# A change to a kernel

A Trainium2 kernel in raw Bass. Each change is traced through the code before it is run; then its result is given, and at the end why.

## The inputs

From the reference program:

~~~python
D_MODEL = 1024
BATCH = 1
SEQ = 512
DEPTH = 1
DEC_BATCH = 8
DEC_SEQ = 16
PAST_LEN = 256
CHUNK = 64
D_A = 512
A_GROUPS = 4
A_GROUP_DIM = D_A // A_GROUPS
GMLP_CHUNK = 128
D_B = 512
B_HEADS = 8
B_HEAD_DIM = D_B // B_HEADS
CONV_WIDTH = 4
LRU_C = 8.0
D_IN = 2 * D_A + 2 * D_B
D_MIX = D_A + D_B
PEER_HEADS = 8
N_KEYS = 128
N_EXPERTS = N_KEYS * N_KEYS
D_KEY = 256
D_HALF = D_KEY // 2
PEER_TOPK = 16
PEER_BLOCK = 128
EPS = 1e-6
kernel_name = "hybrid_gmlp_rglru_peer_stream_step"
_drawn_inputs = setup_inputs
def setup_inputs(seed: int = 0) -> dict:
    key = jax.random.key(seed)
    ks = jax.random.split(key, 32)
    f32 = jnp.float32
    nrm = lambda k, shape, s: jax.random.normal(k, shape, f32) * s
    gain = lambda k, shape: 1.0 + 0.01 * jax.random.normal(k, shape, f32)
    a0 = jax.random.uniform(ks[13], (DEPTH, D_B), f32, 0.9, 0.999) ** (1.0 / LRU_C)
    lam = jnp.log(a0) - jnp.log1p(-a0)
    return {
        "x_prompt": jax.random.normal(ks[0], (BATCH, SEQ, D_MODEL), f32),
        "x_sample": jax.random.normal(ks[1], (DEC_BATCH, DEC_SEQ, D_MODEL), f32),
        "state_conv": jax.random.normal(ks[2], (DEPTH, DEC_BATCH, CONV_WIDTH - 1, D_B), f32),
        "state_lru": 0.5 * jax.random.normal(ks[3], (DEPTH, DEC_BATCH, D_B), f32),
        "g_mix": gain(ks[4], (DEPTH, D_MODEL)),
        "w_in": nrm(ks[5], (DEPTH, D_MODEL, D_IN), D_MODEL ** -0.5),
        "g_v": gain(ks[6], (DEPTH, D_A)),
        "w_s": nrm(ks[7], (DEPTH, A_GROUPS, GMLP_CHUNK, GMLP_CHUNK), GMLP_CHUNK ** -0.5),
        "b_s": 1.0 + 0.1 * jax.random.normal(ks[8], (DEPTH, A_GROUPS, GMLP_CHUNK), f32),
        "conv_w": nrm(ks[9], (DEPTH, CONV_WIDTH, D_B), CONV_WIDTH ** -0.5),
        "conv_b": nrm(ks[10], (DEPTH, D_B), 0.02),
        "w_a": nrm(ks[11], (DEPTH, B_HEADS, B_HEAD_DIM, B_HEAD_DIM), B_HEAD_DIM ** -0.5),
        "b_a": nrm(ks[12], (DEPTH, D_B), 0.02),
        "w_i": nrm(ks[14], (DEPTH, B_HEADS, B_HEAD_DIM, B_HEAD_DIM), B_HEAD_DIM ** -0.5),
        "b_i": nrm(ks[15], (DEPTH, D_B), 0.02),
        "lam": lam,
        "g_out_a": gain(ks[16], (DEPTH, D_A)),
        "g_out_b": gain(ks[17], (DEPTH, D_B)),
        "w_out": nrm(ks[18], (DEPTH, D_MIX, D_MODEL), D_MIX ** -0.5),
        "g_ffn": gain(ks[19], (DEPTH, D_MODEL)),
        "w_q": nrm(ks[20], (DEPTH, D_MODEL, PEER_HEADS * D_KEY), D_MODEL ** -0.5),
        "k_sub1": nrm(ks[21], (DEPTH, N_KEYS, D_HALF), D_HALF ** -0.5),
        "k_sub2": nrm(ks[22], (DEPTH, N_KEYS, D_HALF), D_HALF ** -0.5),
        "u_tab": nrm(ks[23], (DEPTH, N_EXPERTS, D_MODEL), D_MODEL ** -0.5),
        "v_tab": nrm(ks[24], (DEPTH, N_EXPERTS, D_MODEL), PEER_HEADS ** -0.5),
        "g_final": gain(ks[25], (D_MODEL,)),
    }
def setup_inputs(seed=0):
    import zlib
    import numpy as np
    out = dict(_drawn_inputs(seed))
    spreads = {}
    factors = {'g_mix': 10.779,
     'g_v': 30.24,
     'b_a': 7.835,
     'b_i': 6.561,
     'g_out_a': 30.649,
     'g_out_b': 31.888,
     'g_ffn': 25.224,
     'g_final': 174.883,
     'conv_b': 3.157}
    for name, (base, spread) in spreads.items():
        noise = np.random.default_rng([zlib.crc32(name.encode()), seed]).standard_normal(out[name].shape)
        drawn = base * np.exp(spread * noise) if base else spread * noise
        out[name] = __import__('jax').numpy.asarray(drawn.astype(out[name].dtype))
    for name, factor in factors.items():
        out[name] = (out[name] * factor).astype(out[name].dtype)
    return out
~~~

## The kernel

This version passes the check below. Parts that the changes do not touch are left out, as marked.

~~~python
from contextlib import ExitStack
import concourse.bass as bass
from concourse import mybir
F32 = mybir.dt.float32
I32 = mybir.dt.int32
U32 = mybir.dt.uint32
ALU = mybir.AluOpType
ACT = mybir.ActivationFunctionType
AX_X = mybir.AxisListType.X
P = 128
D = 1024
DC = D // P
DH = 512
HC = DH // P
GROUPS = 4
TILES = 5
NB, NT = 8, 16
TAPS = 4
HIST = TAPS - 1
SEGS = NT + HIST
HEADS = 8
TOPK = 16
SLOTS = HEADS * TOPK
PAIRS = SLOTS // 2
RING = 6
DIAGS = 4
PW = 512
WBUFS = 3
EPS = 1e-6
LOWEST = -3.0e38
LRU_C = 8.0
NORMS = 9
FRONTS = [(0,), (1, 2), (3, 4)]
FRONT_OF = {t: f for f, ts in enumerate(FRONTS) for t in ts}
ROUNDS = [4, 8, 8]
ROUND_BASE = [0, 4, 12, 20]
OUT_BASE = [0, 2, 6, 10]
X_PLACE = [0, 1, 2, 3, 0]
IDX_PLACE = [0, 2, 3, 0, 1]
SPARSE = [0, 3, 4]
DENSE = (1, 2)
DTOK = len(DENSE) * P
BLOCKS = 64
VRING = 5
BATCH = 8
BATCHES = DTOK // BATCH
H2_TILES = [0, 2, 3, 4]
LAST = [0, 3, 1, 2, 4]
BANK = [dict(xb=0, gate=2, r=1, i=3, v=0, u=2, spat=1, ya=3, ssq=3),
        dict(xb=0, gate=2, r=0, i=0, v=2, u=0, spat=2, ya=0, ssq=1),
        dict(xb=0, gate=2, r=0, i=0, v=2, u=0, spat=2, ya=0, ssq=1)]
def out_bank(f, h, j):
    return 2 * h if f == 0 else 2 * (1 - j)
STEPS = 33
XB, GATE, VV, UU, OUT0, OUT1, WQ0 = 0, 1, 2, 3, 4, 5, 6
PIECES = 10
PIECE_START = {4: XB, 6: GATE, 10: VV, 13: UU, 20: OUT0, 24: OUT1}
PIECE_END = {5: XB, 7: GATE, 11: VV, 14: UU, 23: OUT0, 25: OUT1}
def rounds_steps(f):
    return 5 * (ROUNDS[f] - 1) + 10
def weave():
    order = [("I", 0, p) for p in range(STEPS)]
    for x in range(10):
        order.append(("II", 0, x))
        if x < 4:
            order.append(("I", 1, x))
# ... lines 67 to 138 left out
ORDER = weave()
def by_vector(s):
    t, k = divmod(s, SLOTS)
    if t == 0:
        return k < SLOTS // 2 and k % 2 == 1
    return k >= SLOTS // 2 or (t == 2 and k % 5 in (1, 3))
WHOLE = len(SPARSE) * SLOTS
ON_PE = [sum(not by_vector(k) for k in range(s + 1)) for s in range(WHOLE)]
ON_DVE = [s + 1 - ON_PE[s] for s in range(WHOLE)]
GATHERS = [("whole" if item[0] == "dot" else "u", item[1]) for item in ORDER if item[0] in ("dot", "udot")]
def ring_places():
    place, lay, begun, at = {}, {}, {}, 0
    for g in GATHERS:
        n = 2 if g[0] == "whole" else 1
        assert at % n == 0
        begun[at] = begun.get(at, 0) + 1
        place[g] = (at, begun[at], lay.get(at + n - 1))
        for h in range(at, at + n):
            lay[h] = g
        at = (at + n) % (2 * RING)
    return place
PLACE = ring_places()
def piece_edges():
    first, done = [], {}
# ... lines 163 to 184 left out
FIRST_USE, DONE_AT = piece_edges()
PARKED = WBUFS + RING // 2
def buffers():
    place, held, fills = {}, {}, [0] * PARKED
    for n, piece in enumerate(FIRST_USE):
        b = n if n < PARKED else min(range(WBUFS), key=lambda k: DONE_AT[held[k]])
        fills[b] += 1
        place[piece] = (b, fills[b], held.get(b))
        held[b] = piece
    return place
BUFFER = buffers()
COLS = {}
# ... lines 197 to 201 left out
NCOLS = _at
class Steps:
    def __init__(self, eng, own, held):
        self.eng, self.own, self.held = eng, own, held
        self.count, self.last = 0, None
    def after(self):
        if self.last is not None:
            self.eng.wait_ge(*self.last)
    def need(self, product):
        self.eng.wait_ge(*product)
        self.eng.sem_inc(self.held, 1)
    def step(self, ins):
        self.count += 1
        ins.then_inc(self.own, 1)
        self.last = (self.own, self.count)
        return self.last
    def gives(self, ins, sem, value):
        ins.then_inc(sem, 1)
        self.last = (sem, value)
        return self.last
def hybrid_layer(nc, x_all, cols, conv_state, lru_state, w_in, w_out, w_q, ws_t, w_a, w_i, keys_t, rows, experts,
                 y_all, v_rows, state_sample, state_prompt):
    with ExitStack() as ctx:
        def sb(name, shape, dt=F32):
            return ctx.enter_context(nc.sbuf_tensor(name, [P] + shape, dt))
        def sem(name):
            return ctx.enter_context(nc.semaphore(name))
        ring = sb("ring", [RING, 2 * D])
        arena = sb("arena", [25616])
        def part(a, n):
            return arena[:, a:a + n]
# ... lines 233 to 240 left out
        tmpA = part(21520, 2048).rearrange("p (j n) -> p j n", j=2)
        tmpB = part(23568, 2048).rearrange("p (j n) -> p j n", j=2)
        cm = part(0, BLOCKS * DTOK).rearrange("p (i t) -> p i t", i=BLOCKS)
        vring = part(16384, VRING * D).rearrange("p (r n) -> p r n", r=VRING)
        hot2 = part(16384, 2048).rearrange("p (b k n) -> p b k n", b=2, k=BATCH)
        hot1 = part(18432, 1024).rearrange("p (b k n) -> p b k n", b=2, k=BATCH)
        qall = part(21520, 4096).rearrange("p (r n) -> p r n", r=HEADS)
        xt = sb("xt", [4, D])
        h2 = sb("h2", [D])
        pick = sb("pick", [D])
        junk = sb("junk", [D], mybir.dt.bfloat16)
        qT = sb("qT", [3 * DTOK])
        idT = qT[:].rearrange("p (q t) -> p q t", q=3)
        g_ffn = sb("g_ffn", [D])
        g_fin = sb("g_fin", [D])
        g_v = sb("g_v", [DH])
        ws = sb("ws", [GROUPS, P])
        wab = sb("wab", [HC, P])
        wib = sb("wib", [HC, P])
        keys = sb("keys", [2, P])
        ident = sb("ident", [P])
        ones = sb("ones", [2])
        ids = sb("ids", [DTOK], I32)
        iota = sb("iota", [P])
        par = sb("par", [NCOLS])
        lamc = sb("lamc", [HC])
        lt = sb("lt", [6, HC])
        carry = sb("carry", [HC, NB])
        cin = sb("cin", [HC, NB])
        last_s = sb("last_s", [HC, NB * (HIST + 1)])
        last_p = sb("last_p", [HC, NB * (HIST + 1)])
        ssq = sb("ssq", [5, 2])
        rms = sb("rms", [5, 2])
        rs = sb("rs", [5, 2])
        rs_ffn = sb("rs_ffn", [TILES])
        eps = sb("eps", [1])
        yrms = sb("yrms", [TILES, 4])
        vals = sb("vals", [2, 2, TOPK])
        idx8 = sb("idx8", [2, 2, TOPK], U32)
        best = sb("best", [2, TOPK])
        sel = sb("sel", [2, TOPK], U32)
        selu = sb("selu", [2, 2, TOPK], U32)
        e12 = sb("e12", [2, 2, TOPK])
        nmax = sb("nmax", [2])
        gexp = sb("gexp", [2, TOPK])
        gsum = sb("gsum", [2, 2])
        gc = sb("gc", [4, SLOTS])
        idc = sb("idc", [4, SLOTS], I32)
        eid = sb("eid", [2, TOPK])
        zd = sb("zd", [DTOK])
        zt = sb("zt", [8])
        ge = sb("ge", [8])
        coef = sb("coef", [8])
        diag = sb("diag", [DIAGS, P])
        srow = pick[:, 0:2 * P].rearrange("p (e k) -> p e k", e=2)
        cand = pick[:, 0:512].rearrange("p (h k) -> p h k", h=2)
        left = pick[:, 512:1024].rearrange("p (h k) -> p h k", h=2)
        eqm = pick[:].rearrange("p (k a) -> p k a", a=TOPK)
        ws_s = pick[:, 0:GROUPS * P].rearrange("p (g n) -> p g n", g=GROUPS)
        accY = ctx.enter_context(nc.psum_tensor("accY", [P, 2, 512], F32))
        pb = ctx.enter_context(nc.psum_tensor("pb", [P, 4, 512], F32))
        pq = ctx.enter_context(nc.psum_tensor("pq", [P, 512], F32))
        psc = ctx.enter_context(nc.psum_tensor("psc", [P, 512], F32))
        pflat = pb[:].rearrange("p a b -> p (a b)")
        par_in = sem("par_in")
        rows_in = sem("rows_in")
        gv_in = sem("gv_in")
        ws_in = sem("ws_in")
        wsp_in = sem("wsp_in")
        wab_in = sem("wab_in")
        st_in = sem("st_in")
        x_in = [sem(f"x_in{t}") for t in range(TILES)]
        piece_in = [sem(f"piece_in{b}") for b in range(PARKED)]
        eps_set = sem("eps_set")
        pool_set = sem("pool_set")
        dve_set = sem("dve_set")
        act_set = sem("act_set")
        dve_step = sem("dve_step")
        dve_held = sem("dve_held")
        pool_held = sem("pool_held")
        squares = sem("squares")
        h_done = sem("h_done")
        turned = sem("turned")
        hTa_done = sem("hTa_done")
        hTv_done = sem("hTv_done")
        piece_done = sem("piece_done")
        copied = sem("copied")
        tapped = sem("tapped")
        gelus = sem("gelus")
        v_done = sem("v_done")
        spat_done = sem("spat_done")
        ya_done = sem("ya_done")
        yaT_done = sem("yaT_done")
        xc_done = sem("xc_done")
        gates_done = sem("gates_done")
        sig_done = sem("sig_done")
        exps_done = sem("exps_done")
        decay_done = sem("decay_done")
        growth_done = sem("growth_done")
# ... lines 340 to 383 left out
        def col(name, j=0, n=1):
            a = COLS[name][0] + j
            return par[:, a:a + n]
# ... lines 387 to 390 left out
        def piece_rows(k):
            if k >= WQ0:
                return w_q_v[:, :, (k - WQ0) * PW:(k - WQ0 + 1) * PW]
            if k >= OUT0:
                return w_out_v[:, :, (k - OUT0) * PW:(k - OUT0 + 1) * PW]
            a = {XB: 2 * PW, GATE: 3 * PW, VV: PW, UU: 0}[k]
            return w_in_v[:, :, a:a + PW]
        def piece_place(f, k):
            b = BUFFER[f, k][0]
            if b < WBUFS:
                return wbuf[:, b]
            r = 2 * (b - WBUFS)
            return ring[:, r:r + 2].rearrange("p r n -> p (r n)").rearrange("p (c n) -> p c n", c=DC)
        def width(f):
            return P * len(FRONTS[f])
        def chan(t, f):
            w = width(f)
            return t[:, 0:HC * w].rearrange("p (m t) -> p m t", m=HC)
# ... lines 409 to 411 left out
        def r_t(f):
            return flatA[:, 0:HC * width(f)]
        def i_t(f):
            return flatA[:, 2 * DH:2 * DH + HC * width(f)]
        def th(f):
            return flatB[:, 0:HC * width(f)]
        def a_t(f):
            return flatB[:, 2 * DH:2 * DH + HC * width(f)]
        def tap(m, k, f):
            if f == 0:
                return xbuf[:, m, 0:NB * SEGS].rearrange("p (b s) -> p b s", b=NB)[:, :, k:k + NT]
            return xbuf[:, m, k:k + 2 * P]
        def xc_of(m, f):
            w = width(f)
            o = xc[:, m * w:(m + 1) * w]
            return o.rearrange("p (b s) -> p b s", b=NB) if f == 0 else o
        def freed(eng, g):
            kind, s = g
            if kind == "u":
                eng.wait_ge(udots, s + 1)
            elif by_vector(s):
                eng.wait_ge(vadds, ON_DVE[s])
            else:
                eng.wait_ge(vdone, ON_PE[s])
        def half(g):
            at = PLACE[g][0]
            return ring[:, at // 2, at % 2 * D:at % 2 * D + D]
        @block.sync
        def _(sp):
            def load_x(t):
                if t == 4:
                    sp.wait_ge(y_out[0], 16)
                sp.dma_start(xt[:, X_PLACE[t]], x_all[t * P:(t + 1) * P, :]).then_inc(x_in[t], 16)
# ... lines 445 to 478 left out
        def _(pool):
# ... lines 480 to 482 left out
            nc.gpsimd.affine_select(out=ident[:], in_=ident[:], compare_op=ALU.not_equal, fill=1.0, base=0,
                                    pattern=[[-1, P]], channel_multiplier=1).then_inc(pool_set, 1)
            nc.gpsimd.iota(ids[:, 0:P], [[1, P]], 0, 0).then_inc(pool_set, 1)
            nc.gpsimd.memset(ones[:], 1.0).then_inc(pool_set, 1)
            nc.gpsimd.memset(ws_s, 0.0).then_inc(pool_set, 1)
# ... lines 488 to 491 left out
            for b in range(NB):
                pool.dma_start(ws_s[b * NT:(b + 1) * NT, :, b * NT:(b + 1) * NT],
                               ws_t[0:NT, :, 0:NT]).then_inc(ws_in, 16)
            pool.dma_start(g_ffn[:], rows[0:1, 0:D].to_broadcast([P, D])).then_inc(rows_in, 16)
            pool.dma_start(keys[:], keys_t).then_inc(rows_in, 16)
            pool.dma_start(g_fin[:], rows[0:1, D:2 * D].to_broadcast([P, D])).then_inc(rows_in, 16)
            pool.dma_start(ws[:], ws_t).then_inc(wsp_in, 16)
            for spatial, loaded, count in ((ws_s, ws_in, 16 * NB), (ws[:], wsp_in, 16)):
# ... lines 500 to 502 left out
            for g in GATHERS:
# ... lines 504 to 515 left out
                if kind == "whole":
                    nc.gpsimd.indirect_dma_start(ring[:, at // 2], None, experts, index).then_inc(gat[at], 16)
                else:
                    nc.gpsimd.indirect_dma_start(half(g), None, halves, index).then_inc(gat[at], 16)
        @block.vector
        def _(v):
            st = Steps(v, dve_step, dve_held)
            V = nc.vector
            v.wait_ge(par_in, 16)
            V.tensor_scalar(lt[:, 0], col("lam", 0, HC), -1.0, None, ALU.mult).then_inc(dve_set, 1)
            v.wait_ge(dve_set, 1)
            V.tensor_tensor(lt[:, 1], lt[:, 0], col("lam", 0, HC), ALU.min).then_inc(dve_set, 1)
            v.wait_ge(act_set, 1)
            V.tensor_scalar(lt[:, 3], lt[:, 2], 2.0, None, ALU.add).then_inc(dve_set, 1)
            v.wait_ge(dve_set, 3)
            V.reciprocal(lt[:, 4], lt[:, 3]).then_inc(dve_set, 1)
# ... lines 532 to 535 left out
            v.wait_ge(dve_set, 6)
            V.tensor_scalar(lt[:, 4], lt[:, 3], 1.0 / 17.0, None, ALU.mult).then_inc(dve_set, 1)
            done = 7
            for k in (15, 13, 11, 9, 7, 5, 3):
# ... lines 540 to 544 left out
            V.scalar_tensor_tensor(out=lt[:, 4], in0=lt[:, 4], scalar=1.0, in1=lt[:, 5], op0=ALU.add,
                                   op1=ALU.mult).then_inc(dve_set, 1)
            V.tensor_scalar(lt[:, 0], col("lam", 0, HC), 0.0, LRU_C, ALU.min, ALU.mult).then_inc(dve_set, 1)
            done += 2
            v.wait_ge(dve_set, done)
            V.scalar_tensor_tensor(out=lamc[:], in0=lt[:, 4], scalar=-2.0 * LRU_C, in1=lt[:, 0], op0=ALU.mult,
                                   op1=ALU.add).then_inc(dve_set, 1)
            v.wait_ge(pool_set, 3)
            V.tensor_copy(iota[:], ids[:, 0:P]).then_inc(dve_set, 1)
            v.wait_ge(dve_set, done + 2)
            conv = [None] * HC
            def front(f, p):
# ... lines 557 to 560 left out
                def by_seg(t):
                    return t.rearrange("p (m b s) -> p m b s", m=HC, b=nb)
# ... lines 563 to 588 left out
                if p == 9:
                    st.after()
                    if f == 0:
# ... lines 592 to 594 left out
                        st.after()
                        st.step(V.memset(xbuf[:, :, 0:HIST], 0.0))
                    else:
                        if f == 1:
                            v.wait_ge(pool_set, 8)
                        st.step(V.tensor_copy(last_p[:, :, 0:HIST], xbuf[:, :, w:w + HIST]))
                        st.after()
                        st.step(V.tensor_copy(xbuf[:, :, 0:HIST], last_p[:, :, 0:HIST]))
                if p == 13:
                    v.wait_ge(squares, NORMS * f + 4)
                    st.step(V.reciprocal(rs[:, 1, 0:nt], rms[:, 1, 0:nt]))
                    if f == 0:
                        v.wait_ge(gv_in, 16)
                    st.after()
                    for j in js:
                        ins = V.scalar_tensor_tensor(out=vg[:, j], in0=vg[:, j], scalar=rs[:, 1, j:j + 1],
                                                     in1=g_v[:], op0=ALU.mult, op1=ALU.mult)
                    st.gives(ins, v_done, f + 1)
                if p == 16:
                    v.wait_ge(spat_done, f + 1)
                    v.wait_ge(gelus, 3 * f + 3)
                    for j in js:
                        for g in range(GROUPS):
                            a = slice(g * P, g * P + P)
                            ins = V.scalar_tensor_tensor(out=ya[:, j, a], in0=pb[:, BANK[f]["spat"] + j, a],
                                                         scalar=col("bs_prompt" if f else "bs_sample", g),
                                                         in1=ya[:, j, a], op0=ALU.add, op1=ALU.mult)
                    st.gives(ins, ya_done, f + 1)
                if p == 14:
                    v.wait_ge(sig_done, 2 * f + 2)
                    st.step(V.tensor_tensor(i_t(f), i_t(f), xc[:, 0:HC * w], ALU.mult))
                    v.wait_ge(decay_done, f + 1)
                    st.gives(V.scalar_tensor_tensor(out=th(f), in0=r_t(f), scalar=1.0, in1=th(f), op0=ALU.add,
                                                    op1=ALU.mult), growth_done, f + 1)
                if p == (15 if f == 0 else 17):
                    v.wait_ge(root_done, f + 1)
                    st.step(V.tensor_tensor(i_t(f), i_t(f), th(f), ALU.mult))
                    a4 = by_seg(a_t(f))[:, :, :, 0]
                    b4 = by_seg(i_t(f))[:, :, :, 0]
                    st.after()
                    st.step(V.tensor_tensor(cin[:, :, 0:nb], a4, carry[:, :, 0:nb], ALU.mult))
                    st.after()
                    st.step(V.tensor_tensor(b4, b4, cin[:, :, 0:nb], ALU.add))
                    st.after()
                    st.step(V.tensor_scalar(a4, a4, 0.0, None, ALU.mult))
                    st.after()
                    for m in range(HC):
                        c = slice(m * w, m * w + w)
                        ins = V.tensor_tensor_scan(th(f)[:, c], a_t(f)[:, c], i_t(f)[:, c], 0.0, ALU.mult, ALU.add)
                    st.step(ins)
                if p == 18:
                    st.after()
                    if f == 0:
                        st.step(V.tensor_copy(last_s[:, :, NB * HIST:], by_seg(th(f))[:, :, :, NT - 1]))
                        st.after()
                        st.gives(V.memset(carry[:, :, 0:1], 0.0), st_ready, 1)
                    else:
                        st.step(V.tensor_copy(carry[:, :, 0:1], chan(flatB, f)[:, :, w - 1:w]))
                        st.after()
                        st.gives(V.tensor_copy(last_p[:, :, HIST:HIST + 1], carry[:, :, 0:1]), st_ready, f + 1)
                    st.after()
                    st.gives(V.tensor_tensor(th(f), th(f), gate[:, 0:HC * w], ALU.mult), yb_done, f + 1)
                if p == 22:
                    v.wait_ge(squares, NORMS * f + 7)
                    st.step(V.reciprocal(rs[:, 2:4, 0:nt], rms[:, 2:4, 0:nt]))
                for n, at in enumerate((23, 24, 25, 26)):
                    h, j = divmod(n, 2)
                    if p == at and j < nt:
                        v.wait_ge(out_done, OUT_BASE[f] + h * nt + j + 1)
                        c = slice(h * 512, h * 512 + 512)
                        x = xt[:, X_PLACE[ts[j]], c]
                        st.after()
                        b = out_bank(f, h, j)
                        st.step(V.scalar_tensor_tensor(out=x, in0=pb[:, b], scalar=rs[:, 2, j:j + 1], in1=x,
                                                       op0=ALU.mult, op1=ALU.add))
                        st.after()
                        ins = V.scalar_tensor_tensor(out=x, in0=pb[:, b + 1], scalar=rs[:, 3, j:j + 1], in1=x,
                                                     op0=ALU.mult, op1=ALU.add)
                        st.gives(ins, added, OUT_BASE[f] + h * nt + j + 1)
                if p == 28:
                    if f == 0:
                        v.wait_ge(rows_in, 48)
                    v.wait_ge(squares, NORMS * f + 9)
                    st.step(V.reciprocal(rs_ffn[:, ts[0]:ts[0] + nt], rms[:, 4, 0:nt]))
                    st.after()
                    for j in js:
                        ins = V.scalar_tensor_tensor(out=tmpA[:, j], in0=xt[:, X_PLACE[ts[j]]],
# ... lines 682 to 686 left out
                    if f:
                        v.wait_ge(q_done, ROUND_BASE[f])
                    per = 512 // w
                    for b in range(nt, 2 * nt):
                        ins = V.tensor_copy(h2T[:, b * per:(b + 1) * per, 0:w],
                                            pb[:, b].rearrange("p (c t) -> p c t", c=per))
                    ins.then_inc(hTv_done, 1)
            def retrieve(f, x):
                for r in range(ROUNDS[f]):
                    at = x - 5 * r
                    if at == 5:
                        v.wait_ge(sc_done, ROUND_BASE[f] + r + 1)
                    if at in (5, 6):
                        best_keys(at - 5)
                    if at == 7:
                        best_sums()
                    if at == 8:
                        next_sums(f, r)
                    if at == 9:
                        pick_numbers(f, r)
                        weights(f, r)
            def top_eight(t, srcs, outs, idxs, lefts, after):
                o = slice(8 * t, 8 * t + 8)
                made = []
                for e in range(2):
                    st.need(after[e])
                    made.append(st.step(V.max(outs[e][:, o], srcs[e])))
                for e in range(2):
                    st.need(made[e])
                    made[e] = st.step(V.max_index(idxs[e][:, o], outs[e][:, o], srcs[e]))
                if t == 0:
                    for e in range(2):
                        made[e] = st.step(V.match_replace(lefts[e], outs[e][:, o], srcs[e], LOWEST))
                return made
            def best_keys(h):
                srcs = [psc[:, (2 * h + e) * P:(2 * h + e + 1) * P] for e in range(2)]
                lefts = [srow[:, e] for e in range(2)]
                outs, idxs = [vals[:, h, e] for e in range(2)], [idx8[:, h, e] for e in range(2)]
                made = top_eight(0, srcs, outs, idxs, lefts, [st.last, st.last])
                top_eight(1, lefts, outs, idxs, None, made)
            def best_sums():
                st.after()
                made = [st.step(V.tensor_tensor(cand[:, h].rearrange("p (a b) -> p a b", a=TOPK),
                                                vals[:, h, 0].unsqueeze(2).to_broadcast([P, TOPK, TOPK]),
                                                vals[:, h, 1].unsqueeze(1).to_broadcast([P, TOPK, TOPK]), ALU.add))
                        for h in range(2)]
                top_eight(0, [cand[:, 0], cand[:, 1]], [best[:, 0], best[:, 1]], [sel[:, 0], sel[:, 1]],
                          [left[:, 0], left[:, 1]], made)
            def next_sums(f, r):
                top_eight(1, [left[:, 0], left[:, 1]], [best[:, 0], best[:, 1]], [sel[:, 0], sel[:, 1]], None,
                          [st.last, st.last])
                guard = st.gives(V.tensor_scalar(nmax[:], best[:, :, 0], -1.0, None, ALU.mult), best_done,
                                 ROUND_BASE[f] + r + 1)
                v.wait_ge(*guard)
                st.step(V.tensor_scalar(selu[:, :, 0], sel[:], 4, None, ALU.logical_shift_right))
                st.step(V.tensor_scalar(selu[:, :, 1], sel[:], TOPK - 1, None, ALU.bitwise_and))
                st.after()
                st.step(V.tensor_tensor(eqm, selu[:].rearrange("p h e k -> p (h e k)").unsqueeze(2).to_broadcast(
                    [P, 4 * TOPK, TOPK]), iota[:, 0:TOPK].unsqueeze(1).to_broadcast([P, 4 * TOPK, TOPK]), ALU.is_equal))
            def by_unit(t, f, r):
                if f == 0:
                    return t[:, 0, 2 * r * TOPK:2 * (r + 1) * TOPK].rearrange("p (h k) -> p h k", h=2)
                a = IDX_PLACE[FRONTS[f][0]]
                return t[:, a:a + 2, r * TOPK:(r + 1) * TOPK]
            def pick_numbers(f, r):
                eq4 = eqm.rearrange("p (q k) a -> p q k a", q=4)
                st.after()
                st.step(V.tensor_tensor(eq4, eq4, idx8[:].rearrange("p h e a -> p (h e) a").unsqueeze(2).to_broadcast(
                    [P, 4, TOPK, TOPK]), ALU.mult))
                st.after()
                st.step(V.tensor_reduce(e12[:].rearrange("p h e k -> p (h e k)"), eqm, AX_X, ALU.add))
                st.after()
                out = eid[:] if f == 1 else by_unit(idc, f, r)
                ins = V.scalar_tensor_tensor(out=out, in0=e12[:, :, 0], scalar=float(P), in1=e12[:, :, 1], op0=ALU.mult,
                                             op1=ALU.add)
                if f == 1:
                    st.step(ins)
                    st.after()
                    ins = V.tensor_scalar(by_unit(idc, f, r), eid[:], 2.0, None, ALU.mult)
                st.gives(ins, idx_ready, ROUND_BASE[f] + r + 1)
            def weights(f, r):
                v.wait_ge(soft_done, ROUND_BASE[f] + r + 1)
                st.step(V.reciprocal(gsum[:, 1], gsum[:, 0]))
                st.after()
                st.step(V.tensor_tensor(by_unit(gc, f, r), gexp[:], gsum[:, 1].unsqueeze(2).to_broadcast(
                    [P, 2, TOPK]), ALU.mult))
            def dot(s):
                g = "whole", s
                if s % SLOTS == 0:
                    v.wait_ge(h2_ready, H2_TILES.index(SPARSE[s // SLOTS]) + 1)
                v.wait_ge(gat[PLACE[g][0]], 16 * PLACE[g][1])
                if s >= 8:
                    v.wait_ge(egelu, s - 7)
                V.tensor_tensor_reduce(out=half(g), in0=half(g), in1=h2[:], scale=1.0, scalar=0.0, op0=ALU.mult,
                                       op1=ALU.add, accum_out=zt[:, s % 8:s % 8 + 1]).then_inc(dots, 1)
            def dot_u(u):
                g = "u", u
                if u == 0:
                    v.wait_ge(h2_done, 2)
                if u == SLOTS:
                    v.wait_ge(h2_ready, 2)
                h = tmpA[:, 0] if u < SLOTS else h2[:]
                v.wait_ge(gat[PLACE[g][0]], 16 * PLACE[g][1])
                V.tensor_tensor_reduce(out=half(g), in0=half(g), in1=h, scale=1.0, scalar=0.0, op0=ALU.mult,
                                       op1=ALU.add, accum_out=zd[:, u:u + 1]).then_inc(udots, 1)
            def add_v(s):
                t = SPARSE[s // SLOTS]
                x = xt[:, X_PLACE[t]]
                v.wait_ge(coefs, s + 1)
                if ON_DVE[s] > 1:
                    v.wait_ge(vadds, ON_DVE[s] - 1)
                V.scalar_tensor_tensor(out=x, in0=ring[:, PLACE["whole", s][0] // 2, D:2 * D],
                                       scalar=coef[:, s % 8:s % 8 + 1], in1=x, op0=ALU.mult, op1=ALU.add
                                       ).then_inc(vadds, 1)
            def adopt(t):
                v.wait_ge(added, OUT_BASE[FRONT_OF[t] + 1])
                if t == 2:
                    v.wait_ge(dots, SLOTS)
                if t == 3:
                    v.wait_ge(prep_turned, 1)
                if t == 4:
                    v.wait_ge(dots, 2 * SLOTS)
                V.scalar_tensor_tensor(out=h2[:], in0=xt[:, X_PLACE[t]], scalar=rs_ffn[:, t:t + 1], in1=g_ffn[:],
                                       op0=ALU.mult, op1=ALU.mult).then_inc(h2_ready, 1)
            def prepare():
                both = idc[:, 2:4].rearrange("p j k -> p (j k)")
                v.wait_ge(udots, DTOK)
                V.tensor_scalar(ids[:], both, 8, None, ALU.logical_shift_right).then_inc(prep_step, 1)
                v.wait_ge(prep_step, 1)
                V.tensor_copy(h2[:, 0:DTOK], ids[:]).then_inc(prep_step, 1)
                v.wait_ge(prep_step, 2)
                V.tensor_scalar(ids[:], both, 1, P - 1, ALU.logical_shift_right, ALU.bitwise_and).then_inc(prep_step, 1)
                v.wait_ge(prep_step, 3)
                V.tensor_copy(h2[:, DTOK:2 * DTOK], ids[:]).then_inc(prep_step, 1)
# ... lines 821 to 823 left out
            def one_hot(h, n):
# ... lines 825 to 831 left out
                a = slice(n * BATCH, (n + 1) * BATCH)
                V.tensor_tensor(hot2[:, k % 2], iota[:].unsqueeze(1).to_broadcast([P, BATCH, P]),
                                idT[:, 1, a].unsqueeze(2).to_broadcast([P, BATCH, P]), ALU.is_equal)
                V.tensor_tensor(hot1[:, k % 2], iota[:, h * BLOCKS:(h + 1) * BLOCKS].unsqueeze(1).to_broadcast(
                    [P, BATCH, BLOCKS]), idT[:, 0, a].unsqueeze(2).to_broadcast([P, BATCH, BLOCKS]), ALU.is_equal
                                ).then_inc(hot_done, 1)
            def flush(h):
                v.wait_ge(blocks, BLOCKS * (h + 1))
                if h == 1:
                    v.wait_ge(flushed, 2)
                for j, t in enumerate(DENSE):
                    x = xt[:, X_PLACE[t]]
                    ins = V.tensor_tensor(x, x, pb[:, 2 * j:2 * j + 2].rearrange("p a b -> p (a b)"), ALU.add)
                    ins.then_inc(flushed if h == 0 else y_taken, 1)
            def take(t):
                n = SPARSE.index(t)
                x = xt[:, X_PLACE[t]]
                v.wait_ge(vdone, ON_PE[SLOTS * (n + 1) - 1])
                v.wait_ge(vadds, ON_DVE[SLOTS * (n + 1) - 1])
                V.tensor_tensor(x, x, accY[:].rearrange("p a b -> p (a b)"), ALU.add).then_inc(y_taken, 1)
            def norm(t):
                n = LAST.index(t)
                x = xt[:, X_PLACE[t]]
                v.wait_ge(y_sq, 2 * n + 2)
                V.reciprocal(yrms[:, n, 2:3], yrms[:, n, 1:2]).then_inc(y_inv, 1)
                v.wait_ge(y_inv, n + 1)
                V.scalar_tensor_tensor(out=x, in0=x, scalar=yrms[:, n, 2:3], in1=g_fin[:], op0=ALU.mult,
                                       op1=ALU.mult).then_inc(y_ready, 1)
# ... lines 860 to 884 left out
        def _(a):
            A = nc.scalar
# ... lines 887 to 889 left out
            for w, sbw in ((w_a, wab), (w_i, wib)):
                for e in range(2):
                    a.dma_start(sbw[64 * e:64 * e + 64, :, 64 * e:64 * e + 64],
                                w.rearrange("(m e) i j -> e i m j", e=2)[e]).then_inc(wab_in, 16)
            a.dma_start(g_v[:], rows[0:1, 2 * D:2 * D + DH].to_broadcast([P, DH])).then_inc(gv_in, 16)
            a.wait_ge(eps_set, 1)
            a.wait_ge(dve_set, 2)
            A.activation(lt[:, 2], lt[:, 1], ACT.Exp).then_inc(act_set, 1)
            def mean_root(f, k, srcs, outs, j, width):
                for n, (src, out) in enumerate(zip(srcs, outs)):
                    ins = A.activation(out, src, ACT.Square, accum_out=ssq[:, j, n:n + 1])
                ins.then_inc(squares, 1)
                a.wait_ge(squares, NORMS * f + k)
                A.activation(rms[:, j, 0:len(srcs)], ssq[:, j, 0:len(srcs)], ACT.Sqrt, bias=eps[:, 0:1],
                             scale=1.0 / width).then_inc(squares, 1)
# ... lines 905 to 1030 left out
            def retrieve(f, x):
                for r in range(ROUNDS[f]):
                    n = ROUND_BASE[f] + r
                    if x == 5 * r + 2 and f < 2:
                        a.wait_ge(q_done, n + 1)
                        if n:
                            a.wait_ge(sc_done, n)
                        A.activation(qT[:, 0:512], pq[:], ACT.Copy).then_inc(qT_done, 1)
                    if x == 5 * r + 8:
                        a.wait_ge(best_done, n + 1)
                        for h in range(2):
                            ins = A.activation(gexp[:, h], best[:, h], ACT.Exp, bias=nmax[:, h:h + 1],
                                               accum_out=gsum[:, 0, h:h + 1])
                        ins.then_inc(soft_done, 1)
            def keep_q(r):
                n = ROUND_BASE[2] + r
                a.wait_ge(q_done, n + 1)
                A.activation(qall[:, r], pq[:], ACT.Copy).then_inc(qT_done, 1)
# ... lines 1049 to 1064 left out
            def prepare():
                a.wait_ge(udots, DTOK)
                A.activation(zd[:], zd[:], ACT.Gelu_apprx_tanh).then_inc(zd_done, 1)
                a.wait_ge(prep_turned, 1)
                A.activation(qT[:, 0:512], pb[:, 0], ACT.Copy)
                A.activation(qT[:, 512:768], pb[:, 1, 0:256], ACT.Copy).then_inc(idT_done, 1)
            def scale_hot(h, n):
                k = BATCHES * h + n
                a.wait_ge(hot_done, k + 1)
                for i in range(BATCH):
                    ins = A.activation(hot1[:, k % 2, i], hot1[:, k % 2, i], ACT.Copy,
                                       scale=idT[:, 2, n * BATCH + i:n * BATCH + i + 1])
                ins.then_inc(hot_scaled, 1)
            def keep(h, n):
                k = BATCHES * h + n
                a.wait_ge(filled, k + 1)
                A.activation(cm[:, :, n * BATCH:(n + 1) * BATCH], pb[:, k % 4].rearrange("p (k i) -> p i k", k=BATCH),
                             ACT.Copy).then_inc(kept, 1)
            def square_y(t):
                n = LAST.index(t)
                a.wait_ge(y_taken, n + 1)
                A.activation(junk[:], xt[:, X_PLACE[t]], ACT.Square, accum_out=yrms[:, n, 0:1]).then_inc(y_sq, 1)
                a.wait_ge(y_sq, 2 * n + 1)
                A.activation(yrms[:, n, 1:2], yrms[:, n, 0:1], ACT.Sqrt, bias=eps[:, 0:1], scale=1.0 / D
                             ).then_inc(y_sq, 1)
            def store_y(t):
                a.wait_ge(y_ready, LAST.index(t) + 1)
                a.dma_start(y_all[t * P:(t + 1) * P, :], xt[:, X_PLACE[t]]).then_inc(y_out[t], 16)
# ... lines 1093 to 1119 left out
        def _(t):
            T = nc.tensor
            def piece(f, k):
                b, fill, _ = BUFFER[f, k]
                t.wait_ge(piece_in[b], 16 * fill)
                return piece_place(f, k)
            def turn(src, bank, n, w):
                for c in range(n):
                    for j in range(w // P):
                        o = bank * 512 + c * w + j * P
                        ins = T.transpose(pflat[:, o:o + P], src[:, j, c * P:(c + 1) * P], ident[:])
                return ins
            def by_channel(f, k, bank, half):
                w = width(f)
                wt = piece(f, k)
                for m in (2 * half, 2 * half + 1):
                    o = bank * 512 + m * w
                    for c in range(DC):
                        ins = T.matmul(pflat[:, o:o + w], wt[:, c, m * P:(m + 1) * P], hT[:, c, 0:w], start=c == 0,
                                       stop=c == DC - 1)
                if half:
                    ins.then_inc(piece_done, 1)
            def by_token(f, k, j):
                wt = piece(f, k)
                b = BANK[f]["v" if k == VV else "u"]
                for c in range(DC):
                    ins = T.matmul(pb[:, b + j], hT[:, c, j * P:(j + 1) * P], wt[:, c], start=c == 0,
                                   stop=c == DC - 1)
                if j == len(FRONTS[f]) - 1:
                    ins.then_inc(piece_done, 1)
            def out_a(f, h, j):
                wt = piece(f, OUT0 + h)
                w = width(f)
                for c in range(HC):
                    T.matmul(pb[:, out_bank(f, h, j)], vflat[:, c * w + j * P:c * w + (j + 1) * P], wt[:, c], start=c == 0,
                             stop=c == HC - 1)
            def out_b(f, h, j):
                wt = piece_place(f, OUT0 + h)
                w = width(f)
                for c in range(HC):
                    ins = T.matmul(pb[:, out_bank(f, h, j) + 1], xc[:, c * w + j * P:c * w + (j + 1) * P], wt[:, HC + c],
                                   start=c == 0, stop=c == HC - 1)
                ins.then_inc(out_done, 1)
# ... lines 1163 to 1261 left out
            def retrieve(f, x):
                w = width(f)
                for r in range(ROUNDS[f]):
                    n = ROUND_BASE[f] + r
                    if f < 2 and x in (5 * r, 5 * r + 1):
                        queries(f, r, x == 5 * r)
                    if x == 5 * r + 4:
                        q = qall[:, r] if f == 2 else qT
                        t.wait_ge(qT_done, n + 1)
                        if n:
                            t.wait_ge(best_done, n)
                        if n == 0:
                            t.wait_ge(rows_in, 48)
                        for u in range(2):
                            for e in range(2):
                                o = (2 * u + e) * P if f == 0 else e * w + u * P
                                ins = T.matmul(psc[:, (2 * u + e) * P:(2 * u + e + 1) * P], q[:, o:o + P],
                                               keys[:, e], start=True, stop=True)
                        ins.then_inc(sc_done, 1)
            def turn_prepared():
                t.wait_ge(prepared, 1)
                t.wait_ge(hTa_done, 6)
                t.wait_ge(hTv_done, 6)
                for q in range(6):
                    ins = T.transpose(pflat[:, q * P:(q + 1) * P], h2[:, q * P:(q + 1) * P], ident[:])
                ins.then_inc(prep_turned, 1)
# ... lines 1288 to 1300 left out
            def add_block(h, i):
                n = BLOCKS * h + i
                if i == 0:
                    t.wait_ge(kept, BATCHES * (h + 1))
                t.wait_ge(v_in[n % VRING], 16 * (n // VRING + 1))
                for j in range(2):
                    for k in range(2):
                        ins = T.matmul(pb[:, 2 * j + k], cm[:, i, j * P:(j + 1) * P],
                                       vring[:, n % VRING, k * 512:(k + 1) * 512], start=i == 0, stop=i == BLOCKS - 1)
                ins.then_inc(blocks, 1)
# ... lines 1311 to 1340 left out
def kernel(**inputs):
# ... lines 1342 to 1345 left out
    def by_channel(x):
        x = x.reshape(x.shape[:-1] + (x.shape[-1] // P, P))
        return np.moveaxis(x, (-1, -2), (0, 1)).reshape(P, -1)
# ... lines 1349 to 1367 left out
    args = [nc.dram_tensor(k, x.shape, mybir.dt.from_np(x.dtype), kind="ExternalInput").ap() for k, x in feed.items()]
    outs = {"y_all": (TILES * P, D), "v_rows": (P, DH), "state_sample": (P, HC * NB * (HIST + 1)),
            "state_prompt": (P, HC * NB * (HIST + 1))}
    args += [nc.dram_tensor(k, s, F32, kind="ExternalOutput").ap() for k, s in outs.items()]
# ... lines 1372 to 1376 left out
    def channels(x):
        x = np.moveaxis(x, (1, 0), (-2, -1))
        return np.ascontiguousarray(x.reshape(x.shape[:-2] + (DH,)))
# ... lines 1380 to 1386 left out
~~~

## The check

Each version is built for the chip and then run in the instruction-level simulator with its race detector on. The run must end, and the outputs must be finite and agree with the reference within bounds. A version can fail by a data race, a semaphore race, a deadlock, NaN or inf, wrong values, a read of memory that it has not written, or a refusal by the build. The simulator fills memory that was never written with NaN and refuses most reads of bytes that still belong to an earlier tile. The race detector takes semaphore waits and drains, with what follows from them, as order. Queue order serves between TensorE's matmuls and transposes, except in the row-tile case below; on another engine it does not order a compute instruction's write after an earlier compute instruction's read, whatever the distance. It also counts as data races, when nothing orders them, two engines on one PSUM bank and 32-partition quadrant, reads included; two matmuls from different row tiles of one tiling mode into one bank and quadrant; and two Pool instructions in which different Q7 cores both read or both write the same 16 partitions, the cores being counted from each operand's start partition. A wait on an engine's compute instruction covers its earlier compute instructions. Most reads of SBUF or PSUM bytes last written under another tensor's name are refused, padding included.

## Change 1, to the kernel above

~~~diff
--- before.py
+++ after.py
@@ -21,6 +21,7 @@
 HEADS = 8
 TOPK = 16
 SLOTS = HEADS * TOPK
+CANDS = TOPK + (TOPK - 1) * 8
 PAIRS = SLOTS // 2
 RING = 6
 DIAGS = 4
@@ -280,6 +281,8 @@
         best = sb("best", [2, TOPK])
         sel = sb("sel", [2, TOPK], U32)
         selu = sb("selu", [2, 2, TOPK], U32)
+        row8 = sb("row8", [2, 2, TOPK], U32)
+        tagged = sb("tagged", [4, TOPK])
         e12 = sb("e12", [2, 2, TOPK])
         nmax = sb("nmax", [2])
         gexp = sb("gexp", [2, TOPK])
@@ -293,8 +296,8 @@
         coef = sb("coef", [8])
         diag = sb("diag", [DIAGS, P])
         srow = pick[:, 0:2 * P].rearrange("p (e k) -> p e k", e=2)
-        cand = pick[:, 0:512].rearrange("p (h k) -> p h k", h=2)
-        left = pick[:, 512:1024].rearrange("p (h k) -> p h k", h=2)
+        cand = pick[:, 0:2 * CANDS].rearrange("p (h k) -> p h k", h=2)
+        left = pick[:, 512:512 + 2 * CANDS].rearrange("p (h k) -> p h k", h=2)
         eqm = pick[:].rearrange("p (k a) -> p k a", a=TOPK)
         ws_s = pick[:, 0:GROUPS * P].rearrange("p (g n) -> p g n", g=GROUPS)
         accY = ctx.enter_context(nc.psum_tensor("accY", [P, 2, 512], F32))
@@ -726,10 +729,13 @@
                 top_eight(1, lefts, outs, idxs, None, made)
             def best_sums():
                 st.after()
-                made = [st.step(V.tensor_tensor(cand[:, h].rearrange("p (a b) -> p a b", a=TOPK),
-                                                vals[:, h, 0].unsqueeze(2).to_broadcast([P, TOPK, TOPK]),
-                                                vals[:, h, 1].unsqueeze(1).to_broadcast([P, TOPK, TOPK]), ALU.add))
-                        for h in range(2)]
+                st.step(V.tensor_tensor(cand[:, :, 0:TOPK], vals[:, :, 0, 0].unsqueeze(2).to_broadcast([P, 2, TOPK]),
+                                        vals[:, :, 1], ALU.add))
+                made = st.step(V.tensor_tensor(
+                    cand[:, :, TOPK:].rearrange("p h (a b) -> p h a b", b=8),
+                    vals[:, :, 0, 1:].unsqueeze(3).to_broadcast([P, 2, TOPK - 1, 8]),
+                    vals[:, :, 1, 0:8].unsqueeze(2).to_broadcast([P, 2, TOPK - 1, 8]), ALU.add))
+                made = [made, made]
                 top_eight(0, [cand[:, 0], cand[:, 1]], [best[:, 0], best[:, 1]], [sel[:, 0], sel[:, 1]],
                           [left[:, 0], left[:, 1]], made)
             def next_sums(f, r):
@@ -738,23 +744,30 @@
                 guard = st.gives(V.tensor_scalar(nmax[:], best[:, :, 0], -1.0, None, ALU.mult), best_done,
                                  ROUND_BASE[f] + r + 1)
                 v.wait_ge(*guard)
-                st.step(V.tensor_scalar(selu[:, :, 0], sel[:], 4, None, ALU.logical_shift_right))
-                st.step(V.tensor_scalar(selu[:, :, 1], sel[:], TOPK - 1, None, ALU.bitwise_and))
+                st.step(V.tensor_scalar(row8[:, :, 0], sel[:], 0xF8, 5, ALU.bitwise_and, ALU.logical_shift_left))
+                st.step(V.tensor_scalar(row8[:, :, 1], sel[:], 7, 8, ALU.bitwise_and, ALU.logical_shift_left))
+                st.step(V.scalar_tensor_tensor(out=tagged[:], in0=iota[:, 0:TOPK].unsqueeze(1).to_broadcast(
+                    [P, 4, TOPK]), scalar=256.0, in1=idx8[:].rearrange("p h e a -> p (h e) a"), op0=ALU.mult,
+                    op1=ALU.add))
                 st.after()
-                st.step(V.tensor_tensor(eqm, selu[:].rearrange("p h e k -> p (h e k)").unsqueeze(2).to_broadcast(
-                    [P, 4 * TOPK, TOPK]), iota[:, 0:TOPK].unsqueeze(1).to_broadcast([P, 4 * TOPK, TOPK]), ALU.is_equal))
+                st.step(V.tensor_scalar(selu[:, :, 0], row8[:, :, 0], 256.0, 256.0, ALU.max, ALU.subtract))
+                st.step(V.tensor_scalar(selu[:, :, 1], row8[:, :, 0], 256.0, 2048.0, ALU.is_equal, ALU.mult))
+                st.after()
+                st.step(V.tensor_tensor(selu[:, :, 1], selu[:, :, 1], row8[:, :, 1], ALU.bitwise_or))
+                st.after()
+                st.step(V.tensor_tensor(eqm.rearrange("p (q k) a -> p q k a", q=4),
+                                        tagged[:].unsqueeze(2).to_broadcast([P, 4, TOPK, TOPK]),
+                                        selu[:].rearrange("p h e k -> p (h e) k").unsqueeze(3).to_broadcast(
+                                            [P, 4, TOPK, TOPK]), ALU.subtract))
             def by_unit(t, f, r):
                 if f == 0:
                     return t[:, 0, 2 * r * TOPK:2 * (r + 1) * TOPK].rearrange("p (h k) -> p h k", h=2)
                 a = IDX_PLACE[FRONTS[f][0]]
                 return t[:, a:a + 2, r * TOPK:(r + 1) * TOPK]
             def pick_numbers(f, r):
-                eq4 = eqm.rearrange("p (q k) a -> p q k a", q=4)
                 st.after()
-                st.step(V.tensor_tensor(eq4, eq4, idx8[:].rearrange("p h e a -> p (h e) a").unsqueeze(2).to_broadcast(
-                    [P, 4, TOPK, TOPK]), ALU.mult))
-                st.after()
-                st.step(V.tensor_reduce(e12[:].rearrange("p h e k -> p (h e k)"), eqm, AX_X, ALU.add))
+                st.step(V.tensor_reduce(e12[:].rearrange("p h e k -> p (h e k)"), eqm, AX_X, ALU.min,
+                                        apply_absolute_value=True))
                 st.after()
                 out = eid[:] if f == 1 else by_unit(idc, f, r)
                 ins = V.scalar_tensor_tensor(out=out, in0=e12[:, :, 0], scalar=float(P), in1=e12[:, :, 1], op0=ALU.mult,
~~~

### Trace

1. The diff, hunk by hunk.
 - `CANDS = TOPK + (TOPK - 1) * 8` = 16 + 120 = 136.
 - New SBUF tensors are `row8` [2,2,16] U32 (256 bytes) and `tagged` [4,16] F32 (256 bytes).
 - `cand` becomes pick[0:272] and `left` becomes pick[512:784], each [2,136].
 - `best_sums` still makes two adds, now split by row kind rather than by head, and both entries of `made` are the second one.
 - `next_sums` goes from 3 steps to 7 after the guard. It makes `row8`, `tagged`, `selu` and then `eqm` as differences.
 - `pick_numbers` drops the multiply by `idx8` and reduces with `ALU.min` and `apply_absolute_value=True`.

2. Space. The growth is 512 bytes, and the total lies near 208 KiB, so it is added up.
 - ring 49152, arena 102464, xt 16384: 168000.
 - h2 and pick 8192, junk 2048, qT 3072, g_ffn and g_fin 8192: 189504.
 - g_v, ws, wab, wib 8192, keys 1024, ident 512, ones 8, ids 1024, iota 512: 200776.
 - lamc and lt 112, carry and cin 256, last_s and last_p 1024: 202168.
 - ssq, rms, rs, rs_ffn, eps, yrms 224: 202392.
 - vals, idx8, best, sel, selu, e12 1280, nmax, gexp, gsum 152: 203824.
 - gc and idc 4096, eid 128, zd 1024, zt, ge, coef 96, diag 2048: 211216.
 - With the two new tensors: 211728.
 
 The Trainium skill's SBUF page gives 224 − 16 = about 208 KiB usable, taken here as about 212,800. That leaves about 1,100 bytes for `par` and any rounding. `NCOLS` is in omitted lines. Per-channel vectors at 4 or 8 columns each and 16 tap columns come to some 60 columns, about 240 bytes. Rounding small tensors up to 32 bytes would add about 200. It appears to fit, with a small margin that cannot be made exact.

3. Does the reduced candidate set still hold the top 16? Both lists are sorted descending, so pair (a,b) is dominated by (a+1)(b+1) − 1 others. Being needed requires (a+1)(b+1) ≤ 16. For a = 0, b reaches 15, and the first 16 entries hold it. For a ≥ 1, b+1 ≤ 8, so eight columns suffice. On ties, a dominating pair has a smaller row or column and sits earlier in the row-major order, which the new layout keeps. The set is complete.

4. Shapes in `best_sums`. The first add has out [P,2,16] with head stride 136. Its in0 is `vals[:, :, 0, 0]` broadcast over 16 and its in1 is `vals[:, :, 1]`, [P,2,16]. In the second, `cand[:, :, TOPK:]` is 120 long and splits as 15 × 8. Its in0 is [2,15,8] with strides 32,1,0 and its in1 is [2,15,8] with strides 32,0,1. These are three free dimensions plus the partition, the same count as the removed multiply by `idx8` needed. Entry (a,b) with a ≥ 1 lands at 16 + 8(a−1) + b, so (1,0) is at 16 and (15,7) at 135. All 136 entries per head are written before `V.max` reads them.

5. Order in `best_sums`. The adds overwrite `srow` (pick[0:256]), which `top_eight(1, ...)` read. `st.after()` waits for the last step, and a wait on an instruction covers its earlier ones. The two adds write disjoint bytes. Could a `V.max` read `cand` before the first add lands? `st.need(after[e])` waits for the second add, which covers the first. `match_replace` then writes left[e] over pick[512:648] and pick[648:784], whose last readers are the previous round's reduce and maxes, several waits back. Uncovered pick bytes 272–511 and 784–1023 are not read by these views.

6. Decoding a position p in `sel`, 0..135. `row8[:, :, 0]` = (p & 0xF8) << 5 = 256·(p>>3), and `row8[:, :, 1]` = (p & 7) << 8.
 - p = 0: 0 and 0. selu0 = max(0,256) − 256 = 0 and selu1 = 0, so a = 0 and b = 0.
 - p = 13: 256 and 1280. selu0 = 0. selu1 = 2048 | 1280 = 3328 = 13·256.
 - p = 16: 512 and 0. selu0 = 256, so a = 1; selu1 = 0.
 - p = 77: 9·256 and 5·256. selu0 = 8·256, and 16 + 8·7 + 5 = 77 agrees.
 - p = 135: 4096 and 1792. selu0 = 15·256 and selu1 = 7·256.
 
 Does `max` then `subtract` go below zero in U32? The floor 256 keeps it at 0 or more. All numbers are below 2^24, where the skill's Vector page says integers are exact in fp32.

7. Operand legality. The first two ops pair a bitwise op with a shift on U32, with integer immediates. The next two pair arithmetic ops with float immediates. No instruction mixes the kinds. `bitwise_or` has U32 on all three operands and writes exactly the bytes of its first input, element for element. `tagged` mixes F32 iota and U32 idx8, and the scalar-operand page describes stream elements as converted on load. Every operand is SBUF on Vector from partition 0, so there is no quadrant mismatch.

8. Is the minimum the right number? `tagged[q,a]` = 256·a + idx8[q,a], with idx8 in 0..127 because both key searches run over 128 entries. The difference is 256·(a − sel) + idx. At a = sel it is idx ≤ 127. At a = sel − 1 its magnitude is 256 − idx ≥ 129. At a = sel + 1 it is ≥ 256. With sel = 0, the least is idx[0]; with sel = 15, a = 14 still gives ≥ 129. The minimum of absolute values is idx exactly, if the flag takes the magnitude of each input before the fold, as its name says. The Trainium skill does not say whether it is legal with `min`; this stays a builder risk.

9. Broadcasting in `eqm`. in0 is `tagged` [4,k broadcast,a], in1 is `selu` [(h e),k,a broadcast], and out is [4,16,16] contiguous, 1024 elements. The q order is (h e) in `tagged`, `selu` and `e12`, so element [q,k,a] pairs correctly. `e12[:, :, 0]` is still the first index, times 128.

10. Order in `next_sums`. `v.wait_ge(*guard)` covers both second max_index ops, so `sel` is complete. `row8` and `tagged` read `sel`, `idx8` and `iota`, all landed. One `st.after()` waits for `tagged` and so covers both `row8` writes. selu0 and selu1 follow in disjoint bytes. A wait precedes the OR, and another precedes the subtract. Does the write of all of pick meet a live read of `left`? Those reads precede the guard.

11. Across steps and rounds. `pick_numbers` begins with `st.after()` on the last step, the subtract or something issued later. Round r reads idx8 at x = 5r+8 and round r+1 writes it from x = 5r+10, behind the waits of the reduce. `row8`, `tagged` and `selu` are rewritten a round later, after many waits. In the removed block, one multiply goes with one `st.after()`; the remaining wait orders subtract before reduce, and the next orders `e12` before its use.

12. Counts. `Steps.step` numbers itself, so +4 and −1 per round shift `dve_step` consistently. `best_done`, `idx_ready` and `soft_done` still get one increment per round. The number of `need` calls, hence of `dve_held`, is unchanged. No printed wait names a fixed `dve_step` value; whether an omitted line does is not seen.

13. Weighing. No race, unwritten read or wrong index follows from the printed lines. The riskiest new access is the read of `cand` by `V.max` after two differently split adds, closed by `made = [made, made]` with `st.need`. What remains is the legality of the absolute-value minimum and the small SBUF margin. The forecast is a pass.

Verdict before the run: it passes the check (chance of passing: 87 in 100).

### Result

The version passed the check. It also gave the right result on a Trainium2 chip.

## Why change 1 passed

A near version was refused by the build:

~~~text
AssertionError: integer add on dt.uint32: both inputs are broadcast or strided along the free dim; the exact integer add streams one of them contiguously — copy one to a contiguous tile first
  line 523, in hybrid_layer: @block.vector
  line 878, in _: retrieve(item[1], item[2])
  line 707, in retrieve: next_sums(f, r)
  line 757, in next_sums: st.step(V.tensor_tensor(selu[:, :, 1], selu[:, :, 1], row8[:, :, 1], ALU.add))
~~~

From that version to this one:

~~~diff
--- before.py
+++ after.py
@@ -745,5 +745,5 @@
                                  ROUND_BASE[f] + r + 1)
                 v.wait_ge(*guard)
-                st.step(V.tensor_scalar(row8[:, :, 0], sel[:], 3, None, ALU.logical_shift_right))
+                st.step(V.tensor_scalar(row8[:, :, 0], sel[:], 0xF8, 5, ALU.bitwise_and, ALU.logical_shift_left))
                 st.step(V.tensor_scalar(row8[:, :, 1], sel[:], 7, 8, ALU.bitwise_and, ALU.logical_shift_left))
                 st.step(V.scalar_tensor_tensor(out=tagged[:], in0=iota[:, 0:TOPK].unsqueeze(1).to_broadcast(
@@ -751,9 +751,8 @@
                     op1=ALU.add))
                 st.after()
-                st.step(V.tensor_scalar(selu[:, :, 0], row8[:, :, 0], 1.0, 1.0, ALU.max, ALU.subtract))
-                st.step(V.tensor_scalar(selu[:, :, 1], row8[:, :, 0], 1.0, 2048.0, ALU.is_equal, ALU.mult))
+                st.step(V.tensor_scalar(selu[:, :, 0], row8[:, :, 0], 256.0, 256.0, ALU.max, ALU.subtract))
+                st.step(V.tensor_scalar(selu[:, :, 1], row8[:, :, 0], 256.0, 2048.0, ALU.is_equal, ALU.mult))
                 st.after()
-                st.step(V.tensor_scalar(selu[:, :, 0], selu[:, :, 0], 8, None, ALU.logical_shift_left))
-                st.step(V.tensor_tensor(selu[:, :, 1], selu[:, :, 1], row8[:, :, 1], ALU.add))
+                st.step(V.tensor_tensor(selu[:, :, 1], selu[:, :, 1], row8[:, :, 1], ALU.bitwise_or))
                 st.after()
                 st.step(V.tensor_tensor(eqm.rearrange("p (q k) a -> p q k a", q=4),
~~~

The easiest place to break is the merge of the two parts of the column number in `next_sums`. Each of `selu[:, :, 1]` and `row8[:, :, 1]` is a [2,16] slice of a [2,2,16] U32 tensor, with a head stride of 32 elements, so neither is one contiguous run.

The near version merged them with `ALU.add`, and the build refused. By the message, the exact integer add on uint32 must stream one input contiguously, and here both are "broadcast or strided". That rule comes from the message. The skill pages describe an exact 32-bit integer add on GPSIMD but state no such layout rule for Vector.

The passing line uses `ALU.bitwise_or`. It gives the same number because the parts share no bit: the first is 0 or 2048, the second (p & 7) << 8, at most 1792. Position 13 gives 2048 | 1280 = 3328 = 13·256. The skill's raw-bit section calls OR exact on the 32-bit lane.

The values also hold. Pairs outside the 136 kept cannot be needed, since (a+1)(b+1) ≤ 16 with a ≥ 1 leaves b ≤ 7. In the reduce, the chosen slot gives at most 127 and every other slot at least 129, so `ALU.min` with `apply_absolute_value=True` returns the number itself.

The trace in hindsight. The forecast was right. Steps 3, 6 and 8 decided it: the candidate set, the decoding of positions and the margin of 127 against 129 all recount. No step's conclusion is false; step 5 only names a wrong unit, since 272–511 and 784–1023 are fp32 elements of `pick`, not bytes.

Step 7 passed the deciding line on its dtypes and on writing the bytes of its first input. It did not note that both inputs are strided, nor that `ALU.add` there would be refused. Step 13 named the read of `cand` as the riskiest access, while the near version broke at the merge.

The run settles two open doubts. The absolute-value minimum was accepted and gave right values, and SBUF held the 512 added bytes; the printed sum of 211728 recounts. Step 2's size of `par` and its rounding were guesses, since `NCOLS` rests on left-out lines, and step 12 left unseen waits open.

To carry over. When a change merges two uint32 slices on Vector, check whether both are strided or broadcast: the builder refuses the integer add then, and a bitwise OR serves only if the two parts share no bit.
